# A change to a kernel

A Trainium2 kernel in raw Bass. Each change is traced through the code before it is run; then its result is given, and at the end why.

## The inputs

From the reference program:

~~~python
D_MODEL = 1024
BATCH = 1
SEQ = 256
DEPTH = 2
D_MIX = D_MODEL
GROUP_W = D_MIX // 4
HEAD_DIM = 64
GLA_HEADS = GROUP_W // HEAD_DIM
GLA_GATE_RANK = 16
GLA_GATE_NORMALIZER = 16.0
GLA_CHUNK = 64
FOX_HEADS = GROUP_W // HEAD_DIM
FOX_BLOCK = 128
SSM_HEADS = GROUP_W // HEAD_DIM
SSM_HEAD_DIM = HEAD_DIM
SSM_GROUPS = 2
SSM_STATE = 128
SSM_CONV = 4
SSM_CHUNK = 128
SSM_XBC = GROUP_W + 2 * SSM_GROUPS * SSM_STATE
SC_GROUPS = 4
SC_CONV = 3
D_FF = 2816
EPS = 1e-6
GLA_COLS = 4 * GROUP_W + GLA_GATE_RANK
FOX_COLS = 3 * GROUP_W + FOX_HEADS
SSM_COLS = GROUP_W + SSM_XBC + SSM_HEADS
SC_COLS = 3 * GROUP_W
IN_COLS = GLA_COLS + FOX_COLS + SSM_COLS + SC_COLS
NSA_HEADS = 8
NSA_KV_HEADS = 2
NSA_GROUP = NSA_HEADS // NSA_KV_HEADS
MOBA_HEADS = 8
MIX_WIDTH = (NSA_HEADS + MOBA_HEADS) * HEAD_DIM
ROT_DIM = HEAD_DIM // 4
ROPE_THETA = 500000.0
CMP_LEN = 32
CMP_STRIDE = 16
CMP_HIDDEN = 256
SLC_BLOCK = 64
SLC_TOPN = 16
WINDOW = 512
MOBA_BLOCK = 256
MOBA_TOPK = 3
def setup_inputs(seed=0):
    out = dict(first_inputs(seed))
    for name, value in second_inputs(seed + 1).items():
        if name != "x":
            out[name + "_2"] = value
    return out
def setup_inputs(seed=0):
    import zlib
    import numpy as np
    out = dict(_drawn_inputs(seed))
    spreads = {}
    factors = {'ffn1_norm': 3.231,
     'gla_b_gate': 3.86,
     'gla_norm': 8.0,
     'fox_b_forget': 2.673,
     'fox_q_norm': 6.02,
     'fox_k_norm': 7.46,
     'fox_out_norm': 4.628,
     'ssm_conv_b': 3.214,
     'ssm_norm': 4.972,
     'sc_out_norm': 5.037,
     'ffn2_norm': 5.89,
     'norm_ffn1_2': 8.0,
     'norm_mix_2': 8.0,
     'pos_ck_2': 8.0,
     'pos_cv_2': 18.985,
     'norm_ffn2_2': 8.0,
     'norm_final_2': 7.847}
    for name, (base, spread) in spreads.items():
        noise = np.random.default_rng([zlib.crc32(name.encode()), seed]).standard_normal(out[name].shape)
        drawn = base * np.exp(spread * noise) if base else spread * noise
        out[name] = jnp.asarray(drawn.astype(out[name].dtype))
    for name, factor in factors.items():
        out[name] = (out[name] * factor).astype(out[name].dtype)
    return out
~~~

## The kernel

This version passes the check below. Parts that the changes do not touch are left out, as marked.

~~~python
from contextlib import ExitStack
import numpy as np
import concourse.bass as bass
from concourse import mybir
F32 = mybir.dt.float32
F32R = mybir.dt.float32r
I32 = mybir.dt.int32
ALU = mybir.AluOpType
ACT = mybir.ActivationFunctionType
AX = mybir.AxisListType.X
P = 128
SEQ, D, FF, DEPTH = 256, 1024, 2816, 2
NT = SEQ // P
KD = D // P
GW, HD, H = 256, 64, 4
# ... lines 16 to 19 left out
RING = 6
AHEAD = 4
STEPS = FF // P
FFN_SLOTS = 3 * STEPS
# ... lines 24 to 32 left out
NCMP = 15
NCT = 16
# ... lines 35 to 46 left out
KSW, Q0, KVC, GATES, VSW, Q1, M0, MV0, CK, M1, M2, M3, MV1, CV = range(14)
# ... lines 48 to 71 left out
    at, out = 0, {}
# ... lines 73 to 81 left out
class Turns:
    def __init__(self):
        self.of, self.count, self.fulls = {}, [0] * 8, [0] * 8
    def add(self, name, bank, by_slot=None, times=1):
        self.of[name] = (bank, self.count[bank], self.fulls[bank], by_slot)
        self.count[bank] += times
        self.fulls[bank] += by_slot is None
def norm_turns(t, w):
    for j in range(KD // 2):
# ... lines 91 to 98 stand in the diff
            t.add(("acc", f, T, half), 4 + 2 * T + half, by_slot=end if (T, half) == (NT - 1, 1) else None)
def out_turns(t, mixer):
    end = FFN_SLOTS + mixer - 1
    for T in range(NT):
        for half in range(2):
            t.add(("wo", T, half), 4 + 2 * T + half, by_slot=end if (T, half) == (NT - 1, 1) else None)
# ... lines 105 to 121 left out
        for name, bank in AFTER1.get(c, ()):
# ... lines 123 to 147 left out
        for at, name, bank in ((GATES_TURNED, "gatesT", 7), (HID0_TURNED, ("hidT", 0), 7), (KC_DONE, "kc", 4), (CMP_SCORED, "cmp_s", 4),
                               (CMP_TURNED, "cmp_pt", 2), (HID1_TURNED, ("hidT", 1), 0), (VC_DONE, "vc", 1),
                               (CMP_WEIGHED, ("cmp_o", 0), 2), (CMP_WEIGHED, ("cmp_o", 1), 3)):
# ... lines 151 to 157 left out
class Layer:
# ... lines 159 to 164 left out
        self.deep = l + blk * DEPTH
        self.each = self.deep + 1
        self.slot0 = l * (LAYER2 if blk else LAYER1) + blk * DEPTH * LAYER1
    def bank(self, name):
        b, k, _, _ = self.turns.of[name]
        return b, self.l * self.turns.count[b] + (self.blk * DEPTH * TURNS1.count[b] + k)
# ... lines 171 to 184 left out
def build(nc, x_d, w_d, gain_d, last_gain_d, par1_d, par2_d, con_d, out_d):
    with ExitStack() as ctx:
        def sb(name, shape, dt=F32):
            return ctx.enter_context(nc.sbuf_tensor(name, shape, dt))
        def sem(name):
            return ctx.enter_context(nc.semaphore(name))
        raw = sb("raw", [P, RING, SLOT])
        whi = sb("whi", [P, RING, SLOT], F32R)
# ... lines 193 to 208 stand in the diff
        maskT = sb("maskT", [P, P], F32R)
        hhi = sb("hhi", [P, 2 * NCT * 2 * NCMP], F32R)
# ... lines 211 to 218 stand in the diff
        def p1(name):
            return par[:, PAR1[name][0]:PAR1[name][1]]
# ... lines 221 to 252 left out
        s_rest = sem("rest_of_con_loaded")
        s_x, s_con, s_par, s_gain, s_out = sem("x_loaded"), sem("con_loaded"), sem("par_loaded"), sem("gain_loaded"), sem("out_stored")
        s_raw = [sem(f"raw_loaded{i}") for i in range(RING)]
        hi_done = sem("hi_done")
        split_done = sem("split_done")
        slot_used = sem("slot_used")
        bank_full = [sem(f"bank_full{b}") for b in range(8)]
        bank_read = [sem(f"bank_read{b}") for b in range(8)]
        sq_done = sem("sq_done")
# ... lines 262 to 271 stand in the diff
        def ev(name):
            if name not in events:
                events[name] = sem(name)
            return events[name]
        def wait_full(eng, L, name):
            b, _, _, by_slot = L.turns.of[name]
            if by_slot is None:
                eng.wait_ge(bank_full[b], L.fulls(name) + 1)
            else:
                eng.wait_ge(slot_used, L.slot0 + (by_slot + 1 + RING))
        def wait_drained(eng, L, name):
            b, k = L.bank(name)
            eng.wait_ge(bank_read[b], k + 2)
        def claim(pe, L, name):
            b, k = L.bank(name)
            pe.wait_ge(bank_read[b], k + 1)
            return bank[b]
        def updated(eng, L, w, T, half):
            if w == 0:
                b, k = L.bank(("acc", 0, T, half))
                eng.wait_ge(bank_read[b], k + 1)
            else:
                wait_drained(eng, L, ("acc", 0, T, half) if w == 1 else ("wo", T, half))
# ... lines 295 to 303 stand in the diff
            else:
                wait_drained(eng, L, ("norm", w, j))
        def gain_of(L, w, k):
            return gain[:, w * KD + k:w * KD + k + 1]
        def psum(L, name):
            return bank[L.bank(name)[0]]
        def full(L, name, ins):
            ins.then_inc(bank_full[L.bank(name)[0]], 1)
        def drained(L, name, ins):
            ins.then_inc(bank_read[L.bank(name)[0]], 1)
# ... lines 314 to 316 left out
            def step(self, ins):
                self.n += 1
                ins.then_inc(self.done, 1)
# ... lines 320 to 335 left out
        behind = dict(zip(range(len(layers)), layers[1:]))
        block = ctx.enter_context(nc.Block())
        @block.sync
        def _(sp):
# ... lines 340 to 347 left out
            def layer(l, blk):
# ... lines 349 to 355 left out
                sp.wait_ge(slot_used, done)
# ... lines 357 to 366 left out
                sp.wait_ge(bank_read[b], used)
# ... lines 368 to 376 left out
            last = Layer(DEPTH, 1)
            sp.wait_ge(slot_used, last.slot0 + RING)
            sp.dma_start(mix[:, SPARE:SPARE + D], last_gain_d).then_inc(s_par, 16)
# ... lines 380 to 389 left out
        def _(pool):
            def split_lo(L, n, i=0):
                place, _ = L.raw_use(n)
                pool.wait_ge(hi_done, L.slot0 + (n + 1) + RING * i)
                nc.gpsimd.tensor_tensor(wlo[:, place, :], raw[:, place, :], whi[:, place, :].bitcast(F32), ALU.subtract).then_inc(split_done, 1)
            pool.sem_inc(split_done, RING)
            for L in layers:
# ... lines 397 to 402 left out
                with pool.Fori(0, FFN_SLOTS // RING) as i:
                    for n in range(RING):
                        split_lo(L, FFN_SLOTS + mixer + n, i)
        @block.tensor
# ... lines 407 to 440 stand in the diff
                for T in range(NT):
                    mm = pe.matmul(out[:, T * P:(T + 1) * P], stat[:, T:T + 1].to_broadcast([P, P]), ident, start=(T == 0), stop=True,
                                   skip_group_check=True)
                full(L, name, mm)
            def tm_half(L, n, out, T):
# ... lines 446 to 448 left out
                for k in range(KD):
                    r, c = L.pos[n + k // 4] % RING, (k % 4) * GW
                    hi, lo = whi[:, r, c:c + GW], wlo[:, r, c:c + GW]
# ... lines 452 to 456 left out
                    if T == NT - 1 and k % 4 == 3:
                        mm.then_inc(slot_used, 1)
# ... lines 459 to 461 left out
            def acc_part(L, n, ahi, alo, acc, half, T, first, last):
                r = L.pos[n] % RING
                o = (claim(pe, L, acc(T, half)) if first else psum(L, acc(T, half)))[:]
                hi, lo = whi[:, r, half * 512:(half + 1) * 512], wlo[:, r, half * 512:(half + 1) * 512]
# ... lines 466 to 471 left out
            def acc_slot(L, n, ahi, alo, acc, first=False, i=0):
# ... lines 473 to 476 left out
                mm.then_inc(slot_used, 1)
            def tail(L, slots, acc, next_norm):
                last = slots[-1][0]
                for half in range(2):
                    for n, ahi, alo, inputs_ready in slots:
# ... lines 482 to 486 left out
                        if half == 1:
                            mm.then_inc(slot_used, 1)
                            if n == slots[0][0]:
                                x_turned(*next_norm, 0)
            def last_tail(L, slots, acc):
                last = slots[-1][0]
                for T in range(NT):
                    for n, ahi, alo, inputs_ready in slots:
# ... lines 495 to 497 left out
                        for half in range(2):
                            mm = acc_part(L, n, ahi, alo, acc, half, T, False, n == last)
                        if T == NT - 1:
                            mm.then_inc(slot_used, 1)
# ... lines 502 to 509 stand in the diff
                            mm = pe.transpose(out[:, c * SEQ + T * P:c * SEQ + (T + 1) * P], x[:, T, k * P:(k + 1) * P], ident)
                    full(L, ("norm", w, j), mm)
            def ffn(L, f, next_norm):
# ... lines 513 to 530 stand in the diff
                    gate_up(5, 0, i + 1, i)
                    down(7, 1, i)
# ... lines 533 to 542 stand in the diff
                else:
                    tail(L, slots, accs, next_norm)
            def mask_scores(out, mask):
                ends = bass.AP(out.tensor, out.offset, [out.ap[0], (2 * P, 2), (1, P)])
                pe.matmul(ends, identR[:], mask.unsqueeze(1).to_broadcast([P, 2, P]), start=True, stop=False, skip_group_check=True)
# ... lines 548 to 569 left out
            def early_tile(L, c, n, out):
                if c in (2, 3):
                    fm_tile(L, n, out, w=1, midway=(lambda: root_spread(L, 1, ("R", "mix"))) if c == 2 else None)
                else:
                    fm_tile(L, n, out, ready=(lambda j: wait_drained(pe, L, ("norm", 1, j))) if c == 4 else None)
            def first_mixer(L):
# ... lines 576 to 585 left out
                def gate_logits():
                    out = claim(pe, L, "gla_z")
                    pe.wait_ge(s_par, 16 * L.deep + 16)
# ... lines 589 to 631 left out
                def state_outputs():
                    out = claim(pe, L, "ssd_y")
                    for h in range(H):
                        wait = wait_drained if h % 2 == 1 else None
                        if wait:
                            wait(pe, L, f"sc{h // 2}")
                    wait_drained(pe, L, "xsT")
                    Mt, xd = m1("Mt", 1536), m1("xd", 512)
                    for t in range(2):
                        c = t * SEQ
                        for e in range(2):
                            h = 2 * t + e
                            pe.matmul(out[half_rows(e), c:c + SEQ], xd[:, h * HD:(h + 1) * HD], Mt[:, h * 384:h * 384 + SEQ], start=(t == 0), stop=False,
                                      skip_group_check=True)
# ... lines 646 to 675 left out
                def branch_sums(b):
                    out = claim(pe, L, f"{b}_sums")
                    pe.wait_ge(ev(f"{b}_squares"), L.l * (2 if b == "fox" else 1) + (2 if b == "fox" else 1))
# ... lines 679 to 714 left out
                def gla_outputs():
# ... lines 716 to 720 left out
                    for t in range(2):
                        for T in range(NT):
                            for e in range(2):
                                h, a = 2 * t + e, e * 512 + (2 * T + t) * P
                                pe.matmul(out[half_rows(e), t * SEQ + T * P:t * SEQ + (T + 1) * P], av[:, T * GW + h * HD:T * GW + (h + 1) * HD], attT[:, a:a + P],
                                          start=(t == 0 and T == 0), stop=False, skip_group_check=True)
                    for t in range(2):
                        for c in range(1, 4):
                            tok, a = t * SEQ + c * HD, ((c - 1) * 2 + t) * P
                            mm = pe.matmul(out[:, tok:tok + HD], Sbd[:, a:a + P], gq[:, tok:tok + HD], start=False, stop=True, skip_group_check=True)
                    full(L, "gla_o", mm)
# ... lines 732 to 738 stand in the diff
                    if c in TURNED1:
                        turn_probs(L, TURNED1[c], m1("P", 1536)[:, TURNED1[c] * 768:(TURNED1[c] + 1) * 768])
# ... lines 741 to 744 left out
                    else:
                        i, t = (c - CHUNKS1) // 2, (c - CHUNKS1) % 2
                        if c < MIX1 - 2:
                            if t == 0:
                                wait_drained(pe, L, f"{BRANCHES[i]}_r")
                            acc_slot(L, FFN_SLOTS + c, sources[i][:, t, :], rests[i][:, t, :], wo, c == CHUNKS1)
                        elif c == MIX1 - 2:
                            made = lambda: wait_drained(pe, L, "sc_r")
# ... lines 753 to 800 left out
            def second_mixer(L):
# ... lines 802 to 812 left out
                def compress(c, s, n, out):
# ... lines 814 to 817 left out
                    for k in range(NCT // CMP_SLOTS):
                        step = s * (NCT // CMP_SLOTS) + k
                        hi, lo = whi[:, r, k * 256:(k + 1) * 256], wlo[:, r, k * 256:(k + 1) * 256]
# ... lines 821 to 824 left out
                    mm.then_inc(slot_used, 1)
# ... lines 826 to 830 left out
                def pair_scores(p):
# ... lines 832 to 836 left out
                    last = 3 + r if kind == "moba" else 1 + r // 2
                    out = [claim(pe, L, ("s", p, h)) for h in range(2)]
                    wait_drained(pe, L, ("rot", ROPED[last]))
# ... lines 840 to 910 left out
                def compressed_weighted():
                    wait_drained(pe, L, "cmp_pt")
                    for j in range(2):
                        out = claim(pe, L, ("cmp_o", j))
                        if j == 0:
                            wait_drained(pe, L, "vc")
                        for c in range(2):
                            r = 2 * j + c
# ... lines 919 to 925 stand in the diff
                    if c in TURNED:
                        turn_probs(L, TURNED[c], m2("P", 1536)[:, TURNED[c] % 2 * 768:(TURNED[c] % 2 + 1) * 768])
                    if c < CHUNKS:
                        chunk(c)
                    else:
# ... lines 931 to 938 left out
                        elif n == KD - 2:
                            made = lambda: wait_drained(pe, L, ("cmp_o", 1))
# ... lines 941 to 949 left out
                    if c == KC_DONE:
                        pe.wait_ge(s_par, 16 * L.deep + 16)
# ... lines 952 to 960 left out
            pe.sem_inc(slot_used, RING)
# ... lines 962 to 970 left out
        def _(act):
            def split_hi(L, n, i=0):
                place, uses = L.raw_use(n)
                act.wait_ge(s_raw[place], 16 * uses + 16 * i + 16)
                act.wait_ge(slot_used, L.slot0 + (L.before(n) + 1 + RING) + RING * i)
                nc.scalar.copy(whi[:, place, :], raw[:, place, :]).then_inc(hi_done, 1)
# ... lines 977 to 983 left out
            def upper_x(L, w, half):
                for j in (2 * half, 2 * half + 1):
# ... lines 986 to 992 stand in the diff
                drained(L, name, nc.scalar.copy(root[:], psum(L, name)[:, 0:SEQ]))
            def norm(L, w, soon):
                if w == 0:
                    act.wait_ge(s_gain, 16 * L.deep + 16)
# ... lines 997 to 1003 left out
            def normalised(L):
                root_kept(L, ("R", "mix"))
                for j in range(KD // 2):
                    act.wait_ge(ev("rescaled"), 4 * L.deep + j + 1)
                    nc.scalar.copy(thi[:, 2 * j:2 * j + 2, :], psum(L, ("norm", 1, j))[:].rearrange("p (k n) -> p k n", k=2)).then_inc(ev("upper_again"), 1)
                    if j < 3:
                        split_hi(L, FFN_SLOTS + AHEAD + 1 + j)
# ... lines 1011 to 1036 stand in the diff
                    wait_full(act, L, name)
                    drained(L, name, nc.scalar.activation(dst, src, func))
                def conv_act(m, at):
                    wait_drained(act, L, ("ip", m))
                    for t in (at, at + 1):
                        ins = nc.scalar.activation(xbcs[:, t, :], xbcs[:, t, :], ACT.Silu, bias=p1("convb")[:, t:t + 1])
                    ins.then_inc(ev(f"xbc_act{m}"), 1)
                def with_squares(name, copy, square, done, source, scale=1.0):
                    wait_full(act, L, name)
                    nc.scalar.activation(square, source, ACT.Square).then_inc(done, 1)
                    drained(L, name, nc.scalar.activation(copy, source, ACT.Copy, scale=scale))
# ... lines 1048 to 1050 left out
                def pair_exps(t):
                    act.wait_ge(sm_max, L.l * 2 + (t + 1))
                    for e in range(2):
                        S, pr = psum(L, ("s", t, e)), m1("P", 1536)[:, (2 * t + e) * 384:(2 * t + e + 1) * 384]
                        for T, cols in ((0, slice(0, P)), (1, slice(P, 3 * P))):
                            f = T * 4 + t * 2 + e
                            ins = nc.scalar.activation(pr[:, cols], S[:, cols], ACT.Exp, bias=m1("nm", 8)[:, f:f + 1], accum_out=m1("rowsum", 8)[:, f:f + 1])
# ... lines 1058 to 1065 stand in the diff
                    if c == 10:
                        take(("ip", ZG), m1("siluz", 512), psum(L, ("ip", ZG))[:], ACT.Silu)
                    if c == 12:
                        take(("ip", GG), m1("silug", 512), psum(L, ("ip", GG))[:], ACT.Silu)
# ... lines 1070 to 1082 left out
                    if c == 24:
                        wait_full(act, L, ("ip", GV))
                        nc.scalar.copy(m1("avs", 256)[0:HD, :], psum(L, ("ip", GV))[HD:2 * HD, 0:GW])
                        drained(L, ("ip", GV), nc.scalar.copy(m1("av", 512), psum(L, ("ip", GV))[:]))
                    if c == 25:
                        kd, kdT = psum(L, "gla_kd"), m1("kdT", 768).rearrange("p (c n) -> p c n", c=3)
                        wait_full(act, L, "gla_kd")
                        for i in range(2):
                            nc.scalar.copy(kdT[0:HD, i, :], kd[HD * i:HD * i + HD, 0:GW])
# ... lines 1092 to 1100 stand in the diff
                    if c >= AHEAD:
                        split_hi(L, FFN_SLOTS + c + AHEAD)
                    if c in (7, 9, 11):
                        conv_act((c - 7) // 2, (2, 4, 0)[(c - 7) // 2])
                    if c == 12:
# ... lines 1106 to 1108 left out
                        nc.scalar.activation(bank[7][:, 0:SEQ], m1("rows", 6 * SEQ)[:, 2 * SEQ:3 * SEQ], ACT.Exp).then_inc(ev("rows_e"), 1)
# ... lines 1110 to 1121 left out
                        wait_drained(act, L, "ssd_y")
                        nc.scalar.activation(m1("sq", 1024)[:, 0:512], m1("Y", 1536)[:, 0:512], ACT.Square).then_inc(ev("ssd_squares"), 1)
                    if c == 30:
# ... lines 1125 to 1133 stand in the diff
                kx = m2("kx", 1024).rearrange("p (c g n) -> p c g n", c=2, g=2)
                keep = {VSW: m2("vsw", 512), MV0: m2("mv", 1024)[:, 0:512], MV1: m2("mv", 1024)[:, 512:1024]}
                def taken(m):
# ... lines 1137 to 1144 left out
                    elif m in (Q0, Q1):
                        act.wait_ge(ev("q_used"), L.l * 2 + (1 + (m == Q1)))
                        c = (m == Q1) * 512
                        drained(L, ("ip", m), nc.scalar.copy(m2("qraw", 1024)[:, c:c + 512], out[:]))
                    elif m == GATES:
                        drained(L, ("ip", m), nc.scalar.activation(m2("gex", SEQ)[0:HD, :], out[0:HD, 0:SEQ], ACT.Exp, scale=-1.0))
                    else:
                        drained(L, ("ip", m), nc.scalar.copy(keep[m], out[:]))
# ... lines 1153 to 1162 left out
                def upper(i, at, source):
                    nc.scalar.copy(thi[:, at:at + 2, :], source.rearrange("p (k n) -> p k n", k=2)).then_inc(thi_done, 1)
# ... lines 1165 to 1169 left out
                for c in range(MIX2):
                    if c - 1 in WEIGHED:
                        p = WEIGHED[c - 1]
                        wait_full(act, L, ("o", p))
                        nc.scalar.copy(m2("R", 256), psum(L, ("o", p))[:, SEQ:2 * SEQ]).then_inc(ev("r_copied"), 1)
# ... lines 1175 to 1180 left out
                    if c in (12, 13):
                        b = c - 12
                        act.wait_ge(ev(f"blk{b}"), L.one)
                        nc.scalar.copy(hhi[:, b * 480:(b + 1) * 480], m2("blk", 960)[:, b * 480:(b + 1) * 480]).then_inc(ev(f"blk_hi{b}"), 1)
# ... lines 1185 to 1191 left out
                    if c - 1 == CMP_TURNED:
                        wait_full(act, L, "cmp_pt")
                        drained(L, "cmp_pt", nc.scalar.copy(m2("cpT", 256), psum(L, "cmp_pt")[:, 0:256]))
                    if c == 28:
                        act.wait_ge(slot_used, L.slot0 + (FFN_SLOTS + LAST[MV1] + 1 + RING))
# ... lines 1197 to 1220 left out
            for T in range(NT):
                for half in range(2):
                    end = layers[-1]
                    wait_drained(act, end, ("acc", 1, T, half))
# ... lines 1225 to 1227 left out
        def _(dve):
# ... lines 1229 to 1246 left out
            def roots(own, squares_done, ready, scratch, tiles=range(NT)):
                dve.wait_ge(sq_done, squares_done)
                n, first = len(tiles), tiles[0]
# ... lines 1250 to 1265 left out
                dve.scalar_tensor_tensor(y, t, 1.5, y, ALU.add, ALU.mult).then_inc(ready, 1)
            def lower_x(L, w, half):
                for j in (2 * half, 2 * half + 1):
# ... lines 1269 to 1275 stand in the diff
                        ins.then_inc(ev("early_lower"), 1)
                    else:
                        drained(L, ("norm", w, j), ins)
            def add_to_x(L, name, factor, half, tiles=range(NT)):
                for T in tiles:
# ... lines 1281 to 1283 left out
            def norm(L, own, w, added=None):
# ... lines 1285 to 1289 left out
            def normalised(L):
                wait_drained(dve, L, ("R", "mix"))
# ... lines 1292 to 1297 left out
                def lower(j):
                    dve.wait_ge(ev("upper_again"), 4 * L.deep + j + 1)
                    drained(L, ("norm", 1, j), dve.tensor_tensor(tlo[:, 2 * j:2 * j + 2, :], psum(L, ("norm", 1, j))[:].rearrange("p (k n) -> p k n", k=2),
# ... lines 1301 to 1305 left out
                lower(KD // 2 - 1)
            def rooted(own, L, m):
                out = psum(L, ("ip", m))[:].rearrange("p (t n) -> p t n", t=2)
                own.link(dve.tensor_tensor(out, out, root[:].unsqueeze(1).to_broadcast([P, 2, SEQ]), ALU.mult))
# ... lines 1310 to 1333 stand in the diff
                dve.wait_ge(s_rest, 16)
                dve.tensor_copy(identR[:], ident)
                dve.tensor_copy(maskT[:], c_("negT"))
                dve.tensor_copy(maskR[:], c_("negq")).then_inc(ev("mask_ready"), 1)
            def convolve(own, dst, src, weights, taps):
# ... lines 1339 to 1353 left out
            def first_mixer(L, own):
# ... lines 1355 to 1358 left out
                dve.wait_ge(s_par, 16 * L.deep + 16)
# ... lines 1360 to 1379 left out
                    drained(L, ("ip", ROWS), dve.scalar_tensor_tensor(na, out[:, SEQ:2 * SEQ], p1("rbias"), nb, ALU.add, ALU.min))
# ... lines 1381 to 1428 left out
                def decayed(h):
                    g, part = h // 2, slice(h * 384, (h + 1) * 384)
                    if h % 2 == 0:
                        wait_full(dve, L, f"sc{g}")
                    wait_drained(dve, L, f"seg{h}")
                    ins = dve.tensor_tensor(m1("Mt", 1536)[:, part], psum(L, f"sc{g}")[:, 0:384], m1("Lm", 1536)[:, part], ALU.mult)
                    if h % 2:
                        drained(L, f"sc{g}", ins)
# ... lines 1437 to 1441 left out
                def state_kept():
# ... lines 1443 to 1449 left out
                    drained(L, "ssd_y", dve.tensor_tensor(Y["ssd"], out[:], m1("siluz", 512), ALU.mult))
# ... lines 1451 to 1470 left out
                def scaled(b):
                    wait_full(dve, L, f"{b}_r")
# ... lines 1473 to 1479 left out
                def lower(b, hi, lo):
                    own.wait()
                    dve.wait_ge(thi_done, 28 * L.deep + (16 + BRANCHES.index(b) + 1))
                    drained(L, f"{b}_r", dve.tensor_tensor(lo, two(psum(L, f"{b}_r")[:]), hi.bitcast(F32), ALU.subtract))
# ... lines 1484 to 1489 left out
                def states():
# ... lines 1491 to 1506 left out
                    dve.tensor_tensor(m1("states", 1152)[:, 384:1152].rearrange("p (g e n) -> p g e n", g=6, e=2),
                                      bc(m1("states", 1152)[:, 0:384].rearrange("p (g n) -> p g n", g=6).unsqueeze(2), [P, 6, 2, HD]),
                                      bc(c_("half").unsqueeze(1).unsqueeze(3), [P, 6, 2, HD]), ALU.mult).then_inc(ev("gla_states"), 1)
                for c in range(MIX1):
# ... lines 1511 to 1531 left out
                        drained(L, ("ip", GQ), dve.scalar_tensor_tensor(gq, psum(L, ("ip", GQ))[:], SCALE, eb, ALU.mult, ALU.mult))
# ... lines 1533 to 1539 left out
                        drained(L, ("ip", GK), dve.tensor_tensor(gk, psum(L, ("ip", GK))[:], enb, ALU.mult))
# ... lines 1541 to 1563 left out
                    if c == 28:
# ... lines 1565 to 1569 left out
                        acc = m1("fT", 1024)[:, 512:1024]
                        drained(L, ("ip", DV), convolve(own, [acc[:, t * SEQ:(t + 1) * SEQ] for t in range(2)], [out[:, t * SEQ:(t + 1) * SEQ] for t in range(2)],
                                                        p1("scw"), 3))
                        lower("fox", yhi[:, 0:2, :], ylo[:, 0:2, :])
                    if c == 30:
# ... lines 1575 to 1577 left out
                        drained(L, ("ip", DB), dve.tensor_tensor(Y["sc"], psum(L, ("ip", DB))[:], m1("fT", 1024)[:, 512:1024], ALU.mult))
# ... lines 1579 to 1594 left out
            def second_mixer(L, own):
# ... lines 1596 to 1603 left out
                gate = m2("gate", 64)
# ... lines 1605 to 1612 left out
                def pair_kept(p):
                    kind, r = pair_of(p)
                    f = slice(p % 2 * 4, p % 2 * 4 + 4)
                    fac, kept = m2("fac", 8)[:, f], [m2("pt", 1536)[:, (p % 2 * 2 + h) * 384:(p % 2 * 2 + h + 1) * 384] for h in range(2)]
# ... lines 1617 to 1629 left out
                def outputs(p):
                    kind, r = pair_of(p)
                    dve.wait_ge(ev("r_copied"), L.l * PAIRS + (p + 1))
                    dst = {"slc": y_sum, "win": m2("ywin", 1024), "moba": y_moba}[kind][:, r * SEQ:(r + 1) * SEQ]
# ... lines 1634 to 1652 left out
                def rope_sum(m):
                    wait_full(dve, L, ("rot", m))
                    wait_drained(dve, L, ("ip", m))
                    dst = roped_of(m)
                    drained(L, ("rot", m), dve.tensor_tensor(dst, psum(L, ("rot", m))[:], dst, ALU.add))
                def block_sums(c, pos):
                    if c == 0:
                        wait_drained(dve, L, ("ip", KVC))
                    for g in range(2):
                        src = m2("kx", 1024)[:, (2 * c + g) * SEQ:(2 * c + g + 1) * SEQ]
                        src = bass.AP(src.tensor, src.offset, [src.ap[0], (2, NCT), (NCT, NCMP)])
                        dst = m2("blk", 960)[:, c * 480:(c + 1) * 480].rearrange("p (k g n) -> p k g n", k=NCT, g=2)[:, :, g, :]
# ... lines 1665 to 1673 left out
                    drained(L, ("ip", m), dve.tensor_copy(m2("hidT", 512)[0:2 * NCMP, c * 256:(c + 1) * 256], psum(L, ("ip", m))[0:2 * NCMP, 0:256]))
                part = lambda ap: ap.rearrange("p (t n) -> p t n", n=32)[:, :, 0:2 * NCMP]
                mine = lambda name, c: part(m2(name, 128)[:, c * 64:(c + 1) * 64])
                def gelu(c):
                    wait_full(dve, L, ("hidT", c))
                    out = psum(L, ("hidT", c))
                    turned, t1, t2 = (part(out[:, i * 64:(i + 1) * 64]) for i in range(3))
# ... lines 1681 to 1691 left out
                    for t in range(2):
                        a, b = (ap.rearrange("p (g n) -> p g n", g=2).unsqueeze(1).to_broadcast([P, 4, 2, NCMP])
                                for ap in (out[:, t * 32:t * 32 + 2 * NCMP], m2("hv", 128)[:, (2 + t) * 32:(2 + t) * 32 + 2 * NCMP]))
                        dst = m2("hvr", 256)[:, t * P:(t + 1) * P].rearrange("p (r g n) -> p r g n", r=4, g=2)[:, :, :, 0:NCMP]
# ... lines 1696 to 1798 left out
def constants():
# ... lines 1800 to 1811 left out
    for at, picks in ((1, ((0, 0, 1), (1, -1, 0))), (3, ((2, 0, 1), (3, -1, 0))), (5, ((2, 1, 0), (3, 0, 1))), (7, ((0, 1, 0), (1, 0, 1)))):
# ... lines 1813 to 1817 left out
    n, T = np.arange(16)[None, None, None, :], np.arange(NT)[None, :, None, None]
# ... lines 1819 to 1822 left out
    cos, sin, turn = np.ones((P, SEQ), np.float32), np.zeros((P, SEQ), np.float32), np.zeros((P, P), np.float32)
# ... lines 1824 to 1847 left out
    for at, col in columns:
# ... lines 1849 to 1866 left out
def second_mixer_slots(w_in, w_ck1, w_cv1, w_out):
# ... lines 1868 to 1873 left out
    turned = [[fm(moba[:, c + t * P:c + (t + 1) * P]) for c in (0, 512)] for t in range(4)]
# ... lines 1875 to 1947 left out
~~~

## The check

Each version is built for the chip and then run in the instruction-level simulator with its race detector on. The run must end, and the outputs must be finite and agree with the reference within bounds. A version can fail by a data race, a semaphore race, a deadlock, NaN or inf, wrong values, a read of memory that it has not written, or a refusal by the build. The simulator fills memory that was never written with NaN and refuses most reads of bytes that still belong to an earlier tile.

## Change 1, to the kernel above

~~~diff
--- before.py
+++ after.py
@@ -91,8 +91,8 @@
         t.add(("norm", w, j), j)
 def ffn_turns(t, f, mixer):
     for s in range(2):
-        t.add(("gu", f, s), s, by_slot=-1, times=STEPS // 2)
-    t.add(("R", f), 2)
+        t.add(("up", f, s), 2 * s + 1, by_slot=-1, times=STEPS // 2)
+    t.add(("R", f), 7)
     end = FFN_SLOTS - 1 + f * (FFN_SLOTS + mixer)
     for T in range(NT):
         for half in range(2):
@@ -193,16 +193,14 @@
         wlo = sb("wlo", [P, RING, SLOT], F32R)
         x = sb("x", [P, NT, D])
         xs = sb("xs", [P, NT, D])
-        thi = sb("thi", [P, KD, SEQ], F32R)
-        tlo = sb("tlo", [P, KD, SEQ], F32R)
+        turned = sb("turned", [P, KD, 2, SEQ], F32R)
+        thi, tlo = turned[:, :, 0, :], turned[:, :, 1, :]
         gain = sb("gain", [P, 3 * KD])
         ones = sb("ones", [P, P])
         root = sb("root", [P, SEQ])
         par = sb("par", [P, max(PAR1_W, PAR2_W)])
-        yhi = sb("yhi", [P, 4, SEQ], F32R)
-        ylo = sb("ylo", [P, 4, SEQ], F32R)
-        ehi = sb("ehi", [P, 4, SEQ], F32R)
-        elo = sb("elo", [P, 4, SEQ], F32R)
+        early = [sb(f"early{i}", [P, 4, 2, SEQ], F32R) for i in range(2)]
+        yhi, ylo = early[0][:, :, 0, :], early[0][:, :, 1, :]
         con = sb("con", [P, CON_W])
         identR = sb("identR", [P, P], F32R)
         maskR = sb("maskR", [P, P], F32R)
@@ -211,8 +209,9 @@
         hlo = sb("hlo", [P, 2 * NCT * 2 * NCMP], F32R)
         stat = sb("stat", [P, 256])
         mix = sb("mix", [P, MIX_W])
-        gu = mix[:, 0:4 * SEQ].rearrange("p (s c n) -> p s c n", s=2, c=2)
+        kept = mix[:, 0:4 * SEQ].rearrange("p (s c n) -> p s c n", s=2, c=2)
         twin = [ctx.enter_context(nc.psum_tensor(f"twin{b}", [P, 1024], F32)) for b in range(4)]
+        tiles = [twin[s][:].rearrange("p (c n) -> p c n", c=2) for s in range(2)]
         bank = [twin[b // 2][:, (b % 2) * 512:(b % 2 + 1) * 512] for b in range(8)]
         def c_(name):
             return con[:, CON[name][0]:CON[name][1]]
@@ -262,10 +261,10 @@
         xs_ready = sem("xs_ready")
         ones_set = sem("ones_set")
         thi_done = sem("thi_done")
+        lower_done, summed, rooted_done = sem("lower_done"), sem("summed"), sem("rooted_done")
         sg_done = sem("sg_done")
         hf_done = sem("hf_done")
         hhi_done = sem("hhi_done")
-        h_ready = sem("h_ready")
         act_own, dve_own = sem("act_own"), sem("dve_own")
         sm_max = sem("sm_max")
         events = {}
@@ -295,9 +294,7 @@
         def ffn_slot(L, w):
             return AHEAD + (0, FFN_SLOTS, FFN_SLOTS + (MIX2 if L.blk else MIX1))[w]
         def turned_x(w, k):
-            if w == 0:
-                return thi[:, k, :], tlo[:, k, :]
-            return (yhi[:, k, :], ylo[:, k, :]) if k < 4 else (ehi[:, k - 4, :], elo[:, k - 4, :])
+            return turned[:, k] if w == 0 else early[k // 4][:, k % 4]
         def early_ready(eng, L, w, j):
             if w == 1:
                 eng.wait_ge(ev("early_lower"), 4 * L.deep + j + 1)
@@ -407,34 +404,36 @@
         def _(pe):
             def wait_slot(L, n, i=0):
                 pe.wait_ge(split_done, L.splits(n) + RING * i)
-            def fm_part(L, n, out, ks, w, start, stop, ready=None):
+            def fm_part(L, n, out, ks, w, start, stop, ready=None, wide=False):
                 r = L.pos[n] % RING
                 for k in ks:
-                    xhi, xlo = turned_x(w, k)
+                    both = turned_x(w, k)
                     if ready is not None and k % 2 == 0:
                         ready(k // 2)
                     hi, lo = whi[:, r, k * P:(k + 1) * P], wlo[:, r, k * P:(k + 1) * P]
-                    pe.matmul(out, hi, xhi, start=start and k == 0, stop=False, skip_group_check=True)
-                    pe.matmul(out, hi, xlo, start=False, stop=False, skip_group_check=True)
-                    mm = pe.matmul(out, lo, xhi, start=False, stop=stop and k == KD - 1, skip_group_check=True)
+                    if wide:
+                        pe.matmul(out, hi, both.rearrange("p c n -> p (c n)"), start=start and k == 0, stop=False, skip_group_check=True)
+                    else:
+                        pe.matmul(out[:, 0:SEQ], hi, both[:, 0, :], start=start and k == 0, stop=False, skip_group_check=True)
+                        pe.matmul(out[:, 0:SEQ], hi, both[:, 1, :], start=False, stop=False, skip_group_check=True)
+                    mm = pe.matmul(out[:, 0:SEQ], lo, both[:, 0, :], start=False, stop=stop and k == KD - 1, skip_group_check=True)
                 return mm
-            def fm_tile(L, n, out, i=0, w=0, ready=None, midway=None):
+            def fm_tile(L, n, out, i=0, w=0, ready=None, midway=None, wide=False):
                 wait_slot(L, n, i)
-                fm_part(L, n, out, range(KD // 2), w, True, False, ready)
+                fm_part(L, n, out, range(KD // 2), w, True, False, ready, wide)
                 if midway is not None:
                     midway()
-                fm_part(L, n, out, range(KD // 2, KD), w, False, True, ready).then_inc(slot_used, 1)
-            def head(L, w, n, out):
+                fm_part(L, n, out, range(KD // 2, KD), w, False, True, ready, wide).then_inc(slot_used, 1)
+            def head(L, w, n, first, second, wide=False):
                 ready = lambda j: early_ready(pe, L, w, j)
-                first, second = out[:, 0:SEQ], out[:, SEQ:2 * SEQ]
                 low, high = range(KD // 2), range(KD // 2, KD)
                 wait_slot(L, n)
-                fm_part(L, n, first, low, w, True, False, ready)
+                fm_part(L, n, first, low, w, True, False, ready, wide)
                 x_turned(L, w, 1)
                 wait_slot(L, n + 1)
-                fm_part(L, n + 1, second, low, w, False, False)
-                fm_part(L, n, first, high, w, False, True, ready).then_inc(slot_used, 1)
-                fm_part(L, n + 1, second, high, w, False, True).then_inc(slot_used, 1)
+                fm_part(L, n + 1, second, low, w, wide, False, None, wide)
+                fm_part(L, n, first, high, w, False, True, ready, wide).then_inc(slot_used, 1)
+                fm_part(L, n + 1, second, high, w, False, True, None, wide).then_inc(slot_used, 1)
             def root_spread(L, w, name):
                 out = claim(pe, L, name)
                 pe.wait_ge(ev("root_ready"), 3 * L.deep + w + 1)
@@ -502,8 +501,8 @@
             def x_turned(L, w, half):
                 for T in range(NT):
                     updated(pe, L, w, T, half)
-                for j in (2 * half, 2 * half + 1):
-                    out = claim(pe, L, ("norm", w, j))
+                outs = [claim(pe, L, ("norm", w, j)) for j in (2 * half, 2 * half + 1)]
+                for j, out in zip((2 * half, 2 * half + 1), outs):
                     for c in range(2):
                         for T in range(NT):
                             k = 2 * j + c
@@ -513,18 +512,19 @@
                 base = f * (FFN_SLOTS + (MIX2 if L.blk else MIX1))
                 steps0 = (2 * L.deep + f) * STEPS
                 accs = lambda T, half: ("acc", f, T, half)
-                def gate_up(n, s, turn, i=0, midway=None):
-                    b, k = L.bank(("gu", f, s))
+                def gate_up(n, s, turn, i=0, midway=None, wide=True):
+                    b, k = L.bank(("up", f, s))
                     pe.wait_ge(bank_read[b], k + turn + 1)
-                    fm_tile(L, base + n, bank[b][:, 0:SEQ], i, 2 * f, midway=midway)
-                    fm_tile(L, base + n + 1, bank[b][:, SEQ:2 * SEQ], i, 2 * f)
+                    fm_tile(L, base + n, bank[2 * s], i, 2 * f, midway=midway, wide=wide)
+                    fm_tile(L, base + n + 1, bank[2 * s + 1], i, 2 * f, wide=wide)
+                def h_ready(step, i=0):
+                    b, k = L.bank(("up", f, step % 2))
+                    pe.wait_ge(bank_read[b], k + step // 2 + 2 + i)
                 def down(n, step, i=0, first=False):
-                    pe.wait_ge(h_ready, steps0 + step + 1 + 2 * i)
+                    h_ready(step, i)
                     c = (step % 2) * SEQ
                     acc_slot(L, base + n, hhi[:, c:c + SEQ], hlo[:, c:c + SEQ], accs, first, i)
-                b, k = L.bank(("gu", f, 0))
-                pe.wait_ge(bank_read[b], k + 1)
-                head(L, 2 * f, base, bank[b])
+                head(L, 2 * f, base, bank[0], bank[1], wide=True)
                 gate_up(2, 1, 0, midway=lambda: root_spread(L, 2 * f, ("R", f)))
                 down(4, 0, first=True)
                 with pe.Fori(0, STEPS // 2 - 2) as i:
@@ -533,10 +533,10 @@
                     gate_up(8, 1, i + 1, i)
                     down(10, 2, i)
                 gate_up(FFN_SLOTS - 7, 0, STEPS // 2 - 1)
-                gate_up(FFN_SLOTS - 5, 1, STEPS // 2 - 1)
+                gate_up(FFN_SLOTS - 5, 1, STEPS // 2 - 1, wide=False)
                 slots = []
                 for n, step, c in ((FFN_SLOTS - 3, STEPS - 3, SEQ), (FFN_SLOTS - 2, STEPS - 2, 0), (FFN_SLOTS - 1, STEPS - 1, 2 * SEQ)):
-                    made = lambda step=step: pe.wait_ge(h_ready, steps0 + step + 1)
+                    made = lambda step=step: h_ready(step)
                     slots.append((base + n, hhi[:, c:c + SEQ], hlo[:, c:c + SEQ], made))
                 if next_norm is None:
                     last_tail(L, slots, accs)
@@ -732,7 +732,8 @@
                 wo = lambda T, half: ("wo", T, half)
                 sources = [hhi[:, 0:512].rearrange("p (t n) -> p t n", t=2), yhi[:, 0:2, :], yhi[:, 2:4, :], thi[:, 0:2, :]]
                 rests = [hlo[:, 0:512].rearrange("p (t n) -> p t n", t=2), ylo[:, 0:2, :], ylo[:, 2:4, :], tlo[:, 0:2, :]]
-                head(L, 1, FFN_SLOTS, claim(pe, L, ("ip", 0)))
+                out = claim(pe, L, ("ip", 0))
+                head(L, 1, FFN_SLOTS, out[:, 0:SEQ], out[:, SEQ:2 * SEQ])
                 for c in range(2, MIX1):
                     if c in SCORED1:
                         pair_scores(SCORED1[c])
@@ -919,7 +920,8 @@
                             mm = pe.matmul(out[:, c * SEQ:(c + 1) * SEQ], m2("vcd", 512)[:, r * P:(r + 1) * P], m2("cpT", 256), start=True, stop=True)
                         full(L, ("cmp_o", j), mm)
                 wo = lambda T, half: ("wo", T, half)
-                head(L, 1, FFN_SLOTS, claim(pe, L, ("ip", KSW)))
+                out = claim(pe, L, ("ip", KSW))
+                head(L, 1, FFN_SLOTS, out[:, 0:SEQ], out[:, SEQ:2 * SEQ])
                 for c in range(2, MIX2):
                     if c in SCORED:
                         pair_scores(SCORED[c])
@@ -986,7 +988,7 @@
                     wait_full(act, L, ("norm", w, j))
                     for c in range(2):
                         k = 2 * j + c
-                        nc.scalar.activation(turned_x(w, k)[0], psum(L, ("norm", w, j))[:, c * SEQ:(c + 1) * SEQ], ACT.Copy,
+                        nc.scalar.activation(turned_x(w, k)[:, 0, :], psum(L, ("norm", w, j))[:, c * SEQ:(c + 1) * SEQ], ACT.Copy,
                                              scale=gain_of(L, w, k)).then_inc(thi_done, 1)
             def root_kept(L, name):
                 wait_full(act, L, name)
@@ -1011,26 +1013,33 @@
             def ffn(L, f, last=False):
                 base = f * (FFN_SLOTS + (MIX2 if L.blk else MIX1))
                 steps0 = (2 * L.deep + f) * STEPS
-                def step(s, j, turn, between, behind, i=0, at=None):
+                def lower_kept(s, j, up, i=0):
+                    act.wait_ge(slot_used, L.slot0 + (base + up + 1 + RING) + RING * i)
+                    nc.scalar.copy(kept[:, s], tiles[s][:, :, SEQ:2 * SEQ]).then_inc(lower_done, 1)
+                def step(s, j, between, behind, i=0, at=None):
                     c = s * SEQ if at is None else at
-                    b, k = L.bank(("gu", f, s))
-                    act.wait_ge(bank_read[b], k + turn + 2)
-                    nc.scalar.activation(gu[:, s, 0, :], gu[:, s, 0, :], ACT.Silu).then_inc(sg_done, 1)
+                    act.wait_ge(rooted_done, steps0 + (j + 1) + 2 * i)
+                    nc.scalar.activation(kept[:, s, 0, :], tiles[s][:, 0, 0:SEQ], ACT.Silu).then_inc(sg_done, 1)
                     for n in between:
                         split_hi(L, base + n, i)
                     act.wait_ge(hf_done, steps0 + (j + 1) + 2 * i)
-                    nc.scalar.copy(hhi[:, c:c + SEQ], gu[:, s, 1, :]).then_inc(hhi_done, 1)
+                    nc.scalar.copy(hhi[:, c:c + SEQ], tiles[s][:, 1, 0:SEQ]).then_inc(hhi_done, 1)
                     for n in behind:
                         split_hi(L, base + n, i)
+                lower_kept(0, 0, 1)
                 root_kept(L, ("R", f))
-                step(0, 0, 0, (), (5, 6))
-                step(1, 1, 0, (7,), (8, 9))
+                step(0, 0, (), (5, 6))
+                lower_kept(1, 1, 3)
+                step(1, 1, (7,), (8, 9))
                 with act.Fori(0, STEPS // 2 - 2) as i:
-                    step(0, 2, i + 1, (10,), (11, 12), i)
-                    step(1, 3, i + 1, (13,), (14, 15), i)
+                    lower_kept(0, 2, 6, i)
+                    step(0, 2, (10,), (11, 12), i)
+                    lower_kept(1, 3, 9, i)
+                    step(1, 3, (13,), (14, 15), i)
                 n = FFN_SLOTS
-                step(0, STEPS - 2, STEPS // 2 - 1, (n - 2,), (n - 1,) if last else (n - 1, n))
-                step(1, STEPS - 1, STEPS // 2 - 1, (), () if last else (n + 1, n + 2), at=2 * SEQ)
+                lower_kept(0, STEPS - 2, n - 6)
+                step(0, STEPS - 2, (n - 2,), (n - 1,) if last else (n - 1, n))
+                step(1, STEPS - 1, (), () if last else (n + 1, n + 2), at=2 * SEQ)
             def first_mixer(L, own):
                 xbcs = m1("xbcs", 6 * SEQ).rearrange("p (t n) -> p t n", t=6)
                 def take(name, dst, src, func=ACT.Copy):
@@ -1058,8 +1067,7 @@
                         drained(L, ("s", t, e), ins)
                 def upper(b, i, dst):
                     act.wait_ge(ev(f"{b}_scaled"), L.one)
-                    nc.scalar.copy(dst, psum(L, f"{b}_r")[:]).then_inc(thi_done, 1)
-                flat = lambda ap: ap.rearrange("p t n -> p (t n)")
+                    nc.scalar.copy(dst, psum(L, f"{b}_r")[:].rearrange("p (t n) -> p t n", t=2)).then_inc(thi_done, 1)
                 act.wait_ge(s_par, 16 * L.deep + 16)
                 normalised(L)
                 for c in range(MIX1):
@@ -1092,9 +1100,9 @@
                         drained(L, "gla_kd", nc.scalar.copy(kdT[0:HD, 2, :], kd[0:HD, GW:2 * GW]))
                     if c == 26:
                         take(("ip", DC), m1("dc", 512), psum(L, ("ip", DC))[:])
-                        upper("ssd", 0, hhi[:, 0:512])
+                        upper("ssd", 0, hhi[:, 0:512].rearrange("p (t n) -> p t n", t=2))
                     if c == 28:
-                        upper("fox", 1, flat(yhi[:, 0:2, :]))
+                        upper("fox", 1, yhi[:, 0:2, :])
                     if c == 30:
                         wait_full(act, L, "gla_o")
                         nc.scalar.activation(m1("sq", 1024)[:, 0:512], psum(L, "gla_o")[:], ACT.Square).then_inc(ev("gla_squares"), 1)
@@ -1125,9 +1133,9 @@
                         wait_drained(act, L, ("ip", DB))
                         nc.scalar.activation(m1("sq", 1024)[:, 512:1024], m1("dy", 512), ACT.Square).then_inc(ev("sc_squares"), 1)
                     if c == 33:
-                        upper("gla", 2, flat(yhi[:, 2:4, :]))
+                        upper("gla", 2, yhi[:, 2:4, :])
                     if c == 34:
-                        upper("sc", 3, flat(thi[:, 0:2, :]))
+                        upper("sc", 3, thi[:, 0:2, :])
             def second_mixer(L, own):
                 normalised(L)
                 nc.scalar.preload_act_table_set("exp_and_others")
@@ -1269,7 +1277,7 @@
                     dve.wait_ge(thi_done, 28 * L.deep + ((0, 8, 20)[w] + 2 * j + 2))
                     for c in range(2):
                         k = 2 * j + c
-                        xhi, xlo = turned_x(w, k)
+                        xhi, xlo = (turned_x(w, k)[:, i, :] for i in range(2))
                         ins = dve.scalar_tensor_tensor(xlo, psum(L, ("norm", w, j))[:, c * SEQ:(c + 1) * SEQ], gain_of(L, w, k),
                                                        xhi.bitcast(F32), ALU.mult, ALU.subtract)
                     if w == 1:
@@ -1310,24 +1318,29 @@
             def ffn(L, f):
                 base = f * (FFN_SLOTS + (MIX2 if L.blk else MIX1))
                 steps0 = (2 * L.deep + f) * STEPS
-                def step(s, j, up, i=0, at=None):
+                def step(s, j, up, i=0, at=None, wide=True):
                     c = s * SEQ if at is None else at
-                    b = L.bank(("gu", f, s))[0]
-                    dve.wait_ge(slot_used, L.slot0 + (base + up + 1 + RING) + RING * i)
-                    dve.tensor_tensor(gu[:, s], bank[b][:].rearrange("p (c n) -> p c n", c=2), root[:].unsqueeze(1).to_broadcast([P, 2, SEQ]),
-                                      ALU.mult).then_inc(bank_read[b], 1)
+                    both, gate, h = tiles[s][:, :, 0:SEQ], kept[:, s, 0, :], tiles[s][:, 1, 0:SEQ]
+                    if wide:
+                        dve.wait_ge(lower_done, (2 * L.deep + f) * (STEPS - 1) + (j + 1) + 2 * i)
+                        dve.tensor_tensor(both, both, kept[:, s], ALU.add).then_inc(summed, 1)
+                        dve.wait_ge(summed, (2 * L.deep + f) * (STEPS - 1) + (j + 1) + 2 * i)
+                    else:
+                        dve.wait_ge(slot_used, L.slot0 + (base + up + 1 + RING) + RING * i)
+                    if j == 0:
+                        wait_drained(dve, L, ("R", f))
+                    dve.tensor_tensor(both, both, root[:].unsqueeze(1).to_broadcast([P, 2, SEQ]), ALU.mult).then_inc(rooted_done, 1)
                     dve.wait_ge(sg_done, steps0 + (j + 1) + 2 * i)
-                    dve.tensor_tensor(gu[:, s, 1, :], gu[:, s, 0, :], gu[:, s, 1, :], ALU.mult).then_inc(hf_done, 1)
+                    dve.tensor_tensor(h, gate, h, ALU.mult).then_inc(hf_done, 1)
                     dve.wait_ge(hhi_done, steps0 + (j + 1) + 2 * i)
-                    dve.tensor_tensor(hlo[:, c:c + SEQ], gu[:, s, 1, :], hhi[:, c:c + SEQ].bitcast(F32), ALU.subtract).then_inc(h_ready, 1)
-                wait_drained(dve, L, ("R", f))
+                    dve.tensor_tensor(hlo[:, c:c + SEQ], h, hhi[:, c:c + SEQ].bitcast(F32), ALU.subtract).then_inc(bank_read[2 * s + 1], 1)
                 step(0, 0, 1)
                 step(1, 1, 3)
                 with dve.Fori(0, STEPS // 2 - 2) as i:
                     step(0, 2, 6, i)
                     step(1, 3, 9, i)
                 step(0, STEPS - 2, FFN_SLOTS - 6)
-                step(1, STEPS - 1, FFN_SLOTS - 4, at=2 * SEQ)
+                step(1, STEPS - 1, FFN_SLOTS - 4, at=2 * SEQ, wide=False)
             def bc(ap, shape):
                 return ap.to_broadcast(shape)
             def set_masks():
~~~

### Trace

1. The hunks, in order.
   - `ffn_turns`: `("gu", f, s)` in bank s becomes `("up", f, s)` in bank 2s+1 with 11 turns. `("R", f)` moves from bank 2 to bank 7. Gate banks 0 and 2 get no FFN turn.
   - Buffers: `thi`/`tlo` become views of `turned`, `yhi`/`ylo` views of `early[0]`, and `ehi`/`elo` become `early[1]`. `gu` becomes `kept`, and `tiles` views two PSUM banks per s.
   - Semaphores: `lower_done`, `summed` and `rooted_done` are added, `h_ready` goes.
   - PE: `fm_part`, `fm_tile` and `head` get `wide`. `x_turned` claims two banks before writing. `gate_up` uses banks 2s and 2s+1, and `h_ready` becomes a wait on `bank_read`.
   - Mixers: `head` receives two slices, and `upper` takes 3-D destinations.
   - ACT and DVE FFN: `lower_kept`, a sum, a root multiply, Silu out of PSUM, and the last step narrow.

2. Space and shapes. `turned` is 8·2·256 elements, equal to the old `thi` plus `tlo`. Two `early` tensors of 4·2·256 equal the four old ones, so SBUF does not grow. A wide matmul streams `both` as 512 columns and writes 512 fp32, which is one bank. Operands pass: the sum has one PSUM input (`both`) and one SBUF input (`kept[:, s]`), and the h and hlo operations likewise have one PSUM input each. The Trainium skill's PSUM page says a second PSUM tensor input would read as zeros, and none occurs here.

3. Are the accumulation bits right in `head`? The first slot starts bank 0 with `start=True` at k=0. The second slot passes `wide` as start, so bank 1 is cleared in the FFN. In the mixers `wide=False`, so the second half of the shared bank keeps the old rule of no second start. The `lo` product adds into columns 0:256, already written by the wide matmul. This is consistent.

4. Step counts. STEPS is 22 and FFN_SLOTS is 66. Wide steps are 0, 1, then 2 and 3 over nine trips (2..19), then 20, which makes 21 per FFN. `(2 * L.deep + f) * (STEPS - 1)` matches for `lower_done` and `summed`. `rooted_done` gets 22. Slots: loop trip 0 waits up=6 and 9; trip 4 waits 30 and 33; trip 8 waits 54 and 57; then 60 and 62. These are the slots of the matching `gate_up` calls.

5. `h_ready(step, i)` waits `k + step // 2 + 2 + i` on bank 2s+1. Step 0 needs k+2, met by the hlo operation of step 0. `down(10, 2, i)` at i=4 is step 10 and needs k+7, which is the sixth drain on bank 1. Step 21 needs k+12, the eleventh drain on bank 3. The values agree.

6. Can gate banks be overwritten early, having no turns? In `head`, `ready(0)` waits for the drain of norm 0 before bank 0 is written, `ready(1)` comes before bank 1, and `ready(2)` and `ready(3)` come before `gate_up(2, 1, 0)` touches banks 2 and 3. Afterwards `x_turned` claims both banks of a half before its first transpose. The claim on bank 1 or 3 waits for the hlo operation, which follows `sg_done` and therefore the ACT read of the gate. Covered.

7. `kept`: ACT writes it in `lower_kept`, DVE reads it after `lower_done`, and Silu overwrites half after `rooted_done`. The next `lower_kept` of that s follows ACT's own wait on `hf_done`. DVE's sum to root multiply is held by `summed`, and root to h by `sg_done`. No unordered pair shows.

8. `R` in bank 7: who else counts turns there? For f=0, `t.add(("R", f), 7)` comes before the acc loop. `acc` for T=1, half=1 is in bank 4+2+1 = 7. The FFN is preceded only by norm turns in banks 0..3, so R has k=0 and `("acc", 0, 1, 1)` has k=1. Before the change that acc had k=0.

9. Which waits are derived from the k of that acc? `updated` is not changed: for `w == 0` it takes `b, k = L.bank(("acc", 0, T, half))` and does `eng.wait_ge(bank_read[b], k + 1)`. It was meant as "every earlier turn of this bank is drained", that is, the previous layer's contribution to x. With k=1 in the first layer it asks for `bank_read[7] >= 2`. `claim` with k=0 waits for 1, so the initial value that the protocol needs is 1, although the initial increments are in left-out lines. The second unit must come from draining R.

10. When does PE make that wait? `ffn(L, 0, ...)` calls `head(L, 0, base, bank[0], bank[1], wide=True)`, which does the low half of slot 0 and then `x_turned(L, w, 1)`. That begins with `for T in range(NT): updated(pe, L, w, T, half)`. T=0 is bank 5, whose acc k is still 0, so it passes. T=1 is bank 7 and needs value 2.

11. Who can supply it? R is written by `root_spread`, called as `midway` of `gate_up(2, 1, 0, ...)`, which stands after `head` in PE's own program. It is drained by ACT's `root_kept`, which waits for R to be full. `acc` (0,1,1) is later still. No other drain on bank 7 belongs before R in this layer. PE therefore waits for an increment that depends on an instruction behind the wait in its own stream. ACT meanwhile waits for slot 1 in `lower_kept(0, 0, 1)`, and DVE for norm 2 or for `lower_done`. Nothing moves.

12. Could the first layer be spared because x comes by DMA? `x_turned` is printed with an unconditional call to `updated`, and its w=0 branch has no case for the layer. In later layers the base adds all previous turns and R of the new layer is again counted, so the same cycle would recur. For w=2 the wait is `wait_drained` of `("wo", T, half)`, which lies before R(1), and for w=1 that of acc 0, after R(0). Only w=0 is hit.

13. Other places, briefly. The narrow last step does not read the stale columns 256:512. `upper` destinations match `two(...)` in `lower`. Left-out uses of `thi` as a flat region cannot be judged. None would be met before step 10.

14. Weighing: the cycle on `bank_read[7]` is certain on every schedule and is met in the first FFN of the first layer, before any output exists. No race or wrong number is found ahead of it. The forecast is a deadlock: PE stops in `updated` for T=1, half=1 while R is still to be issued.

Verdict before the run: it deadlocks (chance of passing: 3 in 100).

### Result

The version deadlocked.

~~~text
DeadlockException: Deadlock detected!
simulate(): machine quiescent with 26 timeline(s) still parked — deadlock:
  core 0 I-11553: parked on SemWait { wait: SyncWait { sync_type: semaphore, id: 134, ant_name: Some("thi_done"), wait_mode: sem_ge_imm, wait_value: Some(6), wait_reg: None }, receive_overhead_ns: 7 }
  core 0 I-14131: parked on SemWait { wait: SyncWait { sync_type: semaphore, id: 113, ant_name: Some("split_done"), wait_mode: sem_ge_reg, wait_value: None, wait_reg: Some("SP_tmp_94") }, receive_overhead_ns: 0 }
  core 0 I-1474: parked on SemWait { wait: SyncWait { sync_type: semaphore, id: 130, ant_name: Some("bank_read7"), wait_mode: sem_ge_imm, wait_value: Some(2), wait_reg: None }, receive_overhead_ns: 12 }
[cut]
~~~

## Trying a fix

Steps 9 to 11 found it: I-1474, parked on bank_read7 for 2, matches the wait in `updated` at T=1, half=1. It must count only turns before `("R", 0)`, so it needs k on R's bank and k + 1 elsewhere; R stays in bank 7.

~~~diff
--- before.py
+++ after.py
@@ -289,5 +289,6 @@
             if w == 0:
                 b, k = L.bank(("acc", 0, T, half))
-                eng.wait_ge(bank_read[b], k + 1)
+                before = k - 1 if b == L.bank(("R", 0))[0] else k
+                eng.wait_ge(bank_read[b], before + 1)
             else:
                 wait_drained(eng, L, ("acc", 0, T, half) if w == 1 else ("wo", T, half))
~~~

The wait on bank 7 becomes 1 in the first layer and the count of all earlier drains in later ones, so x is still protected and R lies outside it. R's own drain comes after PE's wait, and the first claim of `acc` on bank 7 still waits for R. No space or turn total changes. The risk is a fault hidden so far in the wide steps or in left-out lines that use the new views; the printed slot and step counts agree, so passing is likelier. Chance of passing: 77 in 100.

The patched version passed the check.

The pass confirms that bank 7 was what stopped PE, and that nothing hidden behind it, such as the wide steps, fails the check in this version; the patched version was not run on a chip. The patch cures the fault and gives up no part of the change. In later layers the value of the wait on bank 7 is the count of earlier drains plus the initial 1, not that count alone. Its `k - 1` holds while R takes exactly one turn, directly before that acc; a second early turn in `ffn_turns` would need it recomputed.

## Why change 1 failed

The deciding rule comes from the code: the wait in `updated` stands for turns of earlier layers, so its value must not count a turn of the new layer whose drain depends on code behind the wait. Before the change each acc of f=0 was the layer's first turn in banks 4 to 7, because R stood in bank 2, so `k + 1` in `updated` was right.

A chip would hang too (not run). The increment depends on instructions behind the wait in PE's own stream.

The trace in hindsight. The forecast of a deadlock was right. Steps 8 to 10, and what step 11 says of PE and R, decided it.

Step 11 is false in "ACT meanwhile waits for slot 1 in `lower_kept(0, 0, 1)`". The parked wait for `thi_done` 6, which fits DVE at `2 * j + 2` with j=2, shows that ACT's copies of norm 2 were not finished. Slot 1's high half needs those copies drained, so they must precede `lower_kept`. ACT is stopped at norm 2, likely in `wait_full`. The same step's "DVE for norm 2 or for `lower_done`" left a doubt that the message settles for norm 2.

The initial value 1 in step 9 and the preceding turns in step 8 rested on left-out lines, and both the awaited value 2 and the pass of the patched version agree with them. The recurrence in later layers, step 12, was not seen, because the failing run stopped in the first. No second fault was named, and none showed in the patched version.

To carry over. When a buffer's turn is moved into another PSUM bank, recheck every wait that derives its value from the turn index of a later user of either bank. Check that no increment it now requires depends on an instruction behind that wait in the waiting engine's own stream, even where another engine makes the increment, as ACT does here.
